# Hymba layer: windowed attention, state-space scan, gated MLP, adaptive normalisation

A Trainium2 kernel in Tile, and a series of changes to it. Each change is traced through the code, then its result is given.

The kernel carves nearly all of its on-chip data out of a few large tiles (`FR`, `FP`, `FA`, `WV`, `FB`, later `GR` and `GF`) with `view`, whose offsets count 256 fp32 values, and `Ring` hands out such views in rotation. Weights are loaded on the sync queue, most of them through `raw_ring`; those of the projections are split into high and low fp32r parts and multiplied by three TensorE passes in `mm3`, with PSUM banks taken from the four-slot tags "mm" and "sm". The phases, interleaved in part over the two halves of the tokens, are: modulated norm and projections, sliding-window attention, convolution and chunked scan, output projection with the first gate, then a gate-up/down MLP over six blocks of `FBLOCKS` with the second gate and the final norm. Dependencies between engines are tracked from the reads and writes of each tile in program order, so bytes that are reused too early are not refused inside one large tile; the later read simply sees the newer contents.

## The inputs

The reference program's inputs, by name, type and shape:

~~~text
x: float32 [1, 1024, 1024]
c: float32 [1, 1024]
ada_w: float32 [1, 1024, 6144]
ada_b: float32 [1, 6144]
norm1: float32 [1, 1024]
w_in: float32 [1, 1024, 2312]
conv_w: float32 [1, 4, 1024]
conv_b: float32 [1, 1024]
dt_bias: float32 [1, 8]
A_log: float32 [1, 8]
D_skip: float32 [1, 8]
sinks: float32 [1, 8]
attn_out_norm: float32 [1, 512]
ssm_out_norm: float32 [1, 512]
w_o: float32 [1, 1024, 1024]
norm2: float32 [1, 1024]
w_gate_up: float32 [1, 1024, 5632]
w_down: float32 [1, 2816, 1024]
rel_bias: float32 [32, 8]
final_norm: float32 [1024]
~~~

## The kernel

This version passes the check below.

~~~python
from contextlib import ExitStack
import concourse.bass as bass
import concourse.tile as tile
from concourse import mybir
from concourse._compat import with_exitstack
F32 = mybir.dt.float32
F32R = mybir.dt.float32r
AF = mybir.ActivationFunctionType
ALU = mybir.AluOpType
AX = mybir.AxisListType
PSUM = bass.MemoryType.PSUM
DRAM = bass.MemoryType.DRAM
P = 128
D = 1024
KT = 8
NF = 22
WARM = (16, 5)
EPS = 1e-6
NEG = -1e30
C_C, C_ADAB, C_N1, C_N2, C_AON, C_SON, C_CW, C_CB = 0, 8, 56, 64, 72, 76, 80, 112
K_ID, K_TRI, K_STR, K_ONE, K_SEL, K_OH, K_MASK = 0, 128, 256, 384, 512, 524, 908
K_N = 1292
FP_MISC = 1536
FR_N, FP_N, FA_N, FB_N, GR_N, GF_N = 109 * 256 + 128, FP_MISC + 3072, 70 * 256 + 8, 6480, 44 * 256, 50 * 256
FBLOCKS = [list(range(a, b)) for a, b in ((0, 4), (4, 6), (6, 10), (10, 14), (14, 18), (18, 22))]
@with_exitstack
def hymba_layer(ctx: ExitStack, tc: tile.TileContext, x, ada01, ada_rest, w_qk, w_vz, w_xbc,
                w_o, w_gu, w_dn, prm, bc, rel, adab_g, fnorm, cst, out):
    nc = tc.nc
    PS = ctx.enter_context(tc.tile_pool(name="ps", bufs=4, space=PSUM))
    DR = ctx.enter_context(tc.tile_pool(name="dr", bufs=1, space=DRAM))
    p_main = ctx.enter_context(tc.tile_pool(name="p_main", bufs=1))
    FR = p_main.tile([P, FR_N], F32R, name="FR")
    FP = p_main.tile([P, FP_N], F32, name="FP")
    def view(t, kb, shape):
        o, n = int(kb * 256), 1
        for d in shape:
            n *= d
        v = t[:, o:o + n]
        if len(shape) == 2:
            v = v.rearrange("p (a b) -> p a b", a=shape[0])
        elif len(shape) == 3:
            v = v.rearrange("p (a b c) -> p a b c", a=shape[0], b=shape[1])
        return v
    class Ring:
        def __init__(self, slots):
            self.slots, self.i = slots, 0
        def __call__(self, shape):
            t, kb = self.slots[self.i % len(self.slots)]
            self.i += 1
            return view(t, kb, shape)
    def ring_at(t, kb, size, n):
        return Ring([(t, kb + size * i) for i in range(n)])
    def dma(out, in_):
        tc.keep_in_program_order(nc.sync.dma_start(out, in_))
    def mm_bank(name):
        return PS.tile([P, 512], F32, tag="mm", bufs=4, name=name)
    def sm_bank(name):
        return PS.tile([P, 512], F32, tag="sm", bufs=4, name=name)
    def sub(out, a, b):
        nc.vector.tensor_tensor(out=out, in0=a, in1=b, op=ALU.subtract)
    def mul(out, a, b):
        nc.vector.tensor_tensor(out=out, in0=a, in1=b, op=ALU.mult)
    def add(out, a, b):
        nc.vector.tensor_tensor(out=out, in0=a, in1=b, op=ALU.add)
    def split(h, l, raw):
        nc.scalar.copy(h, raw)
        sub(l, raw, h.bitcast(F32))
    def mm3(ps, lh, ll, rh, rl, first, last):
        nc.tensor.matmul(ps, lhsT=lh, rhs=rh, start=first, stop=False)
        nc.tensor.matmul(ps, lhsT=lh, rhs=rl, start=False, stop=False)
        nc.tensor.matmul(ps, lhsT=ll, rhs=rh, start=False, stop=last)
    off = [0]
    def M(n):
        off[0] += n
        assert off[0] <= FP_MISC
        return FP[:, off[0] - n:off[0]]
    rings = {}
    def ring(shape, tag, bufs):
        n = 1
        for d in shape:
            n *= d
        if tag not in rings:
            rings[tag] = [[M(n) for _ in range(bufs)], 0]
        r = rings[tag]
        r[1] += 1
        ap = r[0][(r[1] - 1) % bufs]
        return ap if len(shape) == 1 else ap.rearrange("p (a b) -> p a b", a=shape[0])
    p_f1 = ExitStack()
    FA = p_f1.enter_context(tc.tile_pool(name="p_f1a", bufs=1)).tile([P, FA_N], F32, name="FA")
    p_w = tc.tile_pool(name="p_w", bufs=1)
    WV = p_w.__enter__().tile([P, 5 * 1296], F32R, name="WV")
    raw_ring = ring_at(FP, FP_MISC / 256, 4, 3)
    ws_ring = ring_at(FR, 80, 8, 3)
    xa_t = [view(FA, 4 * t, [D]) for t in range(8)]
    scale_ring = ring_at(FA, 52, 4, 3)
    shift_ring = Ring([(FA, 52), (FA, 10)])
    hf_ring = ring_at(FA, 48, 2, 2)
    gacc_ring = ring_at(FA, 66.03125, 1, 2)
    th_ring = ring_at(FA, 66.03125, 2, 2)
    sq_full = view(FR, 100, [D])
    kc = M(K_OH)
    pt = M(120)
    dma(pt, prm)
    nc.scalar.dma_start(kc, cst[:, 0:K_OH])
    bcb = M(32)
    ident, tri = kc[:, K_ID:K_ID + P], kc[:, K_TRI:K_TRI + P]
    strict, ones = kc[:, K_STR:K_STR + P], kc[:, K_ONE:K_ONE + P]
    mhalf = M(8)
    nc.vector.memset(mhalf, -0.5)
    def rstd_of(ss, n, name, count):
        r = ring([count], f"rstd{count}", 4)
        nc.vector.tensor_scalar(out=r, in0=ss, scalar1=1.0 / n, scalar2=EPS, op0=ALU.mult, op1=ALU.add)
        nc.gpsimd.tensor_tensor(out=r, in0=r, in1=mhalf[:, 0:count], op=ALU.pow)
        return r
    def load_norm_x(t):
        xt = xa_t[t]
        dma(xt, x[t * P:(t + 1) * P, :])
        return xt
    def norm_rows(xt, name):
        ss = ring([1], "ss1", 4)
        nc.scalar.activation(sq_full, xt, AF.Square, accum_out=ss)
        r = rstd_of(ss, D, "r_" + name, 1)
        nc.vector.tensor_scalar(out=xt, in0=xt, scalar1=r, scalar2=None, op0=ALU.mult)
    cond = M(8)
    th8 = M(8)
    nc.scalar.activation(th8, pt[:, C_C:C_C + 8], AF.Tanh, scale=0.5)
    nc.vector.scalar_tensor_tensor(out=cond, in0=th8, scalar=1.0, in1=pt[:, C_C:C_C + 8], op0=ALU.add, op1=ALU.mult)
    nc.vector.tensor_scalar(out=cond, in0=cond, scalar1=0.5, scalar2=None, op0=ALU.mult)
    sel = [kc[:, K_SEL + j:K_SEL + j + 1] for j in range(4)]
    delta = kc[:, K_SEL + 4:K_SEL + 12]
    dtb, dskip, sinkb = bcb[:, 0:8], bcb[:, 16:24], bcb[:, 24:32]
    sh1 = M(8)
    g1 = M(8)
    nb1, nb2 = M(8), M(8)
    for nb, nc_, sec in ((nb1, C_N1, 1), (nb2, C_N2, 4)):
        cb = C_ADAB + 8 * sec
        nc.vector.scalar_tensor_tensor(out=nb, in0=pt[:, cb:cb + 8], scalar=1.0, in1=pt[:, nc_:nc_ + 8], op0=ALU.add, op1=ALU.mult)
    def split_h(h, hf, copy):
        copy(h[:, 0], hf)
        sub(h[:, 1], hf, h[:, 0].bitcast(F32))
    def h_tile(h, xts, kt, g, sh, hf, name, banks, copy, fill=0):
        ps = banks("ps_" + name)
        for i in range(4):
            nc.tensor.transpose(ps[:, i * P:(i + 1) * P], xts[i][:, kt * P:(kt + 1) * P], ident)
            if fill:
                keep_warm(fill)
        if sh is None:
            nc.scalar.activation(hf, ps, AF.Copy, scale=g[:, kt:kt + 1])
        else:
            nc.scalar.activation(hf, ps, AF.Identity, scale=g[:, kt:kt + 1], bias=sh[:, kt:kt + 1])
        split_h(h, hf, copy)
    def wtiles(shape):
        n = 1
        for d in shape:
            n *= d
        raw = raw_ring(shape)
        hl = ws_ring([2, n])
        h, l = hl[:, 0], hl[:, 1]
        if len(shape) == 2:
            h, l = (v.rearrange("p (a b) -> p a b", a=shape[0]) for v in (h, l))
        return raw, h, l
    def load_w(src, shape):
        raw, h, l = wtiles(shape)
        dma(raw, src)
        split(h, l, raw)
        return h, l
    def ada_load(sec, kt, ring_):
        blk = ring_([8, P])
        dma(blk, ada01[sec, kt])
        return blk
    def ada_block(sec, kt, blk, dst, norm_col=0, nb=None):
        a = gacc_ring([2, P])
        for kk in range(8):
            j = kk % 2
            if kk < 2:
                nc.vector.tensor_scalar(out=a[:, j], in0=blk[:, kk], scalar1=cond[:, kk:kk + 1], scalar2=None, op0=ALU.mult)
            else:
                nc.vector.scalar_tensor_tensor(out=a[:, j], in0=blk[:, kk], scalar=cond[:, kk:kk + 1], in1=a[:, j], op0=ALU.mult, op1=ALU.add)
        add(a[:, 0], a[:, 0], a[:, 1])
        ps = mm_bank(f"ps_gv{sec}_{kt}")[:, 0:1]
        nc.tensor.matmul(ps, lhsT=a[:, 0], rhs=ones[:, 0:1], start=True, stop=True)
        k = slice(kt, kt + 1)
        if nb is None:
            add(dst[:, k], ps, pt[:, C_ADAB + 8 * sec + kt:C_ADAB + 8 * sec + kt + 1])
        else:
            nc.vector.tensor_scalar(out=dst[:, k], in0=ps, scalar1=pt[:, norm_col + kt:norm_col + kt + 1], scalar2=nb[:, k], op0=ALU.mult, op1=ALU.add)
    qkw = [view(FR, 80 + 5 * kt, [2, 640]) if kt < 4 else view(WV, 1296 / 256 * (kt - 3), [2, 640]) for kt in range(KT)]
    def scale_load(kt):
        blk = ada_load(1, kt, scale_ring)
        raw = raw_ring([640])
        dma(raw, w_qk[kt])
        return blk, raw
    def scale_step(kt, blk, raw):
        ada_block(1, kt, blk, g1, C_N1, nb1)
        split(qkw[kt][:, 0], qkw[kt][:, 1], raw)
    def qk_banks(half):
        return [sm_bank(f"qk{half}_{f}") for f in range(4)] + [mm_bank(f"qk{half}_4")]
    def qk_mm(acc, h, kt):
        for f in range(5):
            fs = slice(f * P, (f + 1) * P)
            mm3(acc[f], qkw[kt][:, 0, fs], qkw[kt][:, 1, fs], h[:, 0], h[:, 1], kt == 0, kt == KT - 1)
    hts = [[view(FR, 32 * half + 4 * kt, [2, 512]) for kt in range(KT)] for half in range(2)]
    qk = [view(FA, 56.03125, [5, 512]), view(FA, 0, [5, 512])]
    hfa = [view(FA, 32 + 2 * kt, [512]) for kt in range(KT)]
    def h0_tile(kt):
        h_tile(hts[0][kt], xa, kt, g1, None, hfa[kt], f"h0_{kt}", mm_bank, nc.scalar.copy)
    def shift_step(kt):
        ada_block(0, kt, ada_load(0, kt, shift_ring), sh1)
        k = slice(kt, kt + 1)
        nc.scalar.copy(shr[:, kt, 0:1], sh1[:, k])
        sub(shr[:, kt, 1:2], sh1[:, k], shr[:, kt, 0:1].bitcast(F32))
    def h1_tile(kt):
        h_tile(hts[1][kt], xb, kt, g1, sh1, hf_ring([512]), f"h1_{kt}", mm_bank, nc.scalar.copy)
    shr = view(FR, 108, [8, 2])
    warm = mm_bank("warm")
    def keep_warm(n):
        for i in range(n):
            nc.tensor.matmul(warm[:, 0:P], lhsT=ident, rhs=ident, start=True, stop=True)
    blk0 = ada_load(1, 0, scale_ring)
    xa = [load_norm_x(t) for t in range(4)]
    raw0 = raw_ring([640])
    dma(raw0, w_qk[0])
    keep_warm(WARM[0])
    ada_block(1, 0, blk0, g1, C_N1, nb1)
    for t in range(4):
        norm_rows(xa[t], f"xa{t}")
    acc5 = qk_banks(0)
    h_tile(hts[0][0], xa, 0, g1, None, hfa[0], "h0_0", mm_bank, nc.scalar.copy, WARM[1])
    split(qkw[0][:, 0], qkw[0][:, 1], raw0)
    scale_step(1, *scale_load(1))
    nc.scalar.dma_start(bcb, bc.partition_broadcast(P))
    for kt in range(KT):
        if kt == 4:
            xb = [load_norm_x(t) for t in range(4, 8)]
            for t in range(4):
                norm_rows(xb[t], f"xb{t}")
        if kt + 1 < KT:
            h0_tile(kt + 1)
        else:
            h1_tile(0)
        qk_mm(acc5, hts[0][kt], kt)
        if kt + 2 < KT:
            scale_step(kt + 2, *scale_load(kt + 2))
        else:
            shift_step(kt + 2 - KT)
    for f in range(5):
        nc.scalar.copy(qk[0][:, f], acc5[f])
    acc5 = qk_banks(1)
    for kt in range(KT):
        if kt + 1 < KT:
            h1_tile(kt + 1)
        qk_mm(acc5, hts[1][kt], kt)
        if kt + 2 < KT:
            shift_step(kt + 2)
        nc.scalar.activation(hfa[kt], hfa[kt], AF.Identity, bias=sh1[:, kt:kt + 1])
        split_h(hts[0][kt], hfa[kt], nc.scalar.copy)
    nc.vector.tensor_scalar(out=bcb[:, 16:24], in0=bcb[:, 16:24], scalar1=0.5, scalar2=None, op0=ALU.mult)
    aneg = M(8)
    nc.scalar.activation(aneg, bcb[:, 8:16], AF.Exp)
    nc.vector.tensor_scalar(out=aneg, in0=aneg, scalar1=-1.0, scalar2=None, op0=ALU.mult)
    aneg4 = M(32).rearrange("p (r h) -> p r h", r=4)
    for r in range(4):
        nc.vector.tensor_scalar(out=aneg4[:, r], in0=aneg, scalar1=1.0 if r < 2 else -1.0, scalar2=None, op0=ALU.mult)
    for f in range(5):
        nc.scalar.copy(qk[1][:, f], acc5[f])
    qkb = M(8)
    qkr = view(FA, 66.03125, [640])
    pss = [mm_bank(f"ps_qkb{e}") for e in range(2)]
    for kt in range(KT):
        for e in range(2):
            for j in range(2):
                nc.tensor.matmul(pss[e][0:2, 0:320], lhsT=shr[:, kt], rhs=qkw[kt][:, j, 320 * e:320 * e + 320], start=kt == 0 and j == 0, stop=kt == KT - 1 and j == 1)
    for e in range(2):
        nc.scalar.copy(qkr[0:2, 320 * e:320 * e + 320], pss[e][0:2, 0:320])
    ps = sm_bank("ps_qkbt")
    for f in range(5):
        nc.tensor.matmul(ps[:, f:f + 1], lhsT=qkr[0:2, f * P:(f + 1) * P], rhs=ones[0:2, 0:1], start=True, stop=True)
    nc.vector.tensor_copy(qkb[:, 0:5], ps[:, 0:5])
    for f in range(5):
        nc.vector.tensor_scalar(out=qk[0][:, f], in0=qk[0][:, f], scalar1=qkb[:, f:f + 1], scalar2=None, op0=ALU.add)
    wv = []
    for kt in range(KT):
        raw = raw_ring([648])
        dma(raw, w_vz[kt])
        w2 = view(WV, 1296 / 256 * (kt - 3), [2, 648]) if kt >= 3 else view(FR, 64 + 5.0625 * kt, [2, 648])
        h, l = w2[:, 0], w2[:, 1]
        split(h, l, raw)
        wv.append((h, l))
    v_sb = [view(FA, 10 + 0.5 * t, [P]) for t in range(8)]
    gz_ring = ring_at(FA, 32, 2, 2)
    gz_d = [DR.tile([P, 512], F32, tag=f"gzd{t}", name=f"gzd{t}") for t in range(8)]
    dtr = M(64).rearrange("p (a b) -> p a b", a=8)
    def vz_tile(t):
        hb, o = hts[t // 4], (t % 4) * P
        pa, pb = mm_bank(f"vza{t}"), mm_bank(f"vzb{t}")
        for half, ps in ((0, pa), (1, pb)):
            c = slice(324 * half, 324 * half + 324)
            for kt in range(KT):
                hh, hl = hb[kt][:, 0, o:o + P], hb[kt][:, 1, o:o + P]
                mm3(ps[:, 0:324], hh, hl, wv[kt][0][:, c], wv[kt][1][:, c], kt == 0, kt == KT - 1)
        nc.scalar.copy(v_sb[t], pa[:, 0:P])
        gz = gz_ring([512])
        for ps, a, b, o2 in ((pa, 128, 324, 0), (pb, 0, 316, 196)):
            n = b - a
            th = th_ring([512])
            nc.scalar.activation(th[:, 0:n], ps[:, a:b], AF.Tanh, scale=0.5)
            nc.vector.scalar_tensor_tensor(out=gz[:, o2:o2 + n], in0=th[:, 0:n], scalar=1.0, in1=ps[:, a:b], op0=ALU.add, op1=ALU.mult)
        add(dtr[:, t], pb[:, 316:324], dtb)
        nc.scalar.dma_start(gz_d[t], gz)
    def fm_tile(half, h, l, bank, kts=range(KT)):
        for kt in kts:
            mm3(bank, h[:, kt], l[:, kt], hts[half][kt][:, 0], hts[half][kt][:, 1], kt == 0, kt == KT - 1)
    for t in range(4):
        vz_tile(t)
    oh = view(FA, 44, [384])[0:32]
    nc.scalar.dma_start(oh, cst[0:32, K_OH:K_OH + 384])
    mk = view(FA, 45.5, [384])[0:8]
    nc.scalar.dma_start(mk, cst[0:8, K_MASK:K_MASK + 384])
    relt = M(8)[0:32]
    nc.scalar.dma_start(relt, rel)
    ps = sm_bank("ps_rel")
    nc.tensor.matmul(ps[0:8, 0:384], lhsT=relt, rhs=oh, start=True, stop=True)
    grow = view(FA, 52, [384])[0:8]
    nc.vector.scalar_tensor_tensor(out=grow, in0=ps[0:8, 0:384], scalar=8.0, in1=mk, op0=ALU.mult, op1=ALU.add)
    gd = DR.tile([8, 384], F32, tag="gd", name="gd")
    nc.scalar.dma_start(gd, grow)
    gr = DR.tile([P, 3072], F32, tag="gr", name="gr")
    nc.scalar.dma_start(gr, bass.AP(gd.tensor, gd.offset, [[0, P], [1, 3072]]))
    tb = view(FA, 36, [8, 256])
    nc.scalar.dma_start(tb, bass.AP(gr.tensor, gr.offset + 127, [[3071, P], [384, 8], [1, 256]]))
    def ada_row(sec, parts):
        n = D // len(parts)
        for kk in range(8):
            raw = raw_ring([D])
            dma(raw, ada_rest[sec - 2, kk])
            for i, a in enumerate(parts):
                r = raw[:, n * i:n * i + n]
                if kk == 0:
                    nc.vector.tensor_scalar(out=a, in0=r, scalar1=cond[:, 0:1], scalar2=None, op0=ALU.mult)
                else:
                    nc.vector.scalar_tensor_tensor(out=a, in0=r, scalar=cond[:, kk:kk + 1], in1=a, op0=ALU.mult, op1=ALU.add)
    def gate_row(sec, a):
        ada_row(sec, [a])
        row = raw_ring([D])[0:1]
        dma(row, adab_g[(sec - 2) // 3:(sec - 2) // 3 + 1])
        add(a[0:1], a[0:1], row)
    def gate(sec, g, a):
        for e in range(2):
            ps = sm_bank(f"psg{sec}_{e}")
            nc.tensor.matmul(ps, lhsT=ones, rhs=a[:, 512 * e:512 * e + 512], start=True, stop=True)
            nc.scalar.copy(g[e], ps)
    arow = view(FA, 16, [D])
    gate1 = [view(FA, 14, [512]), view(FA, 48, [512])]
    gate_row(2, arow)
    xw = [load_w(w_xbc[f], [KT, P]) for f in range(3)]
    for t in range(4, 8):
        vz_tile(t)
    gate(2, gate1, arow)
    p_w.__exit__(None, None, None)
    FB = p_f1.enter_context(tc.tile_pool(name="p_f1b", bufs=1)).tile([P, FB_N], F32, name="FB")
    mix = [[view(FR, 64, [2, 4, 512]), view(FR, 0, [2, 4, 512])], [view(FR, 16, [2, 4, 512]), view(FR, 32, [2, 4, 512])]]
    y_ring = ring_at(FA, 44, 2, 1)
    def mix_out(yn, t, part, name):
        m, o = mix[t // 4][part], (t % 4) * P
        ps = sm_bank("psm_" + name)
        for k in range(4):
            nc.tensor.transpose(ps[:, k * P:(k + 1) * P], yn[:, k * P:(k + 1) * P], ident)
        pv = ps.rearrange("p (k t) -> p k t", k=4)
        nc.scalar.copy(m[:, 0, :, o:o + P], pv)
        sub(m[:, 1, :, o:o + P], pv, m[:, 0, :, o:o + P].bitcast(F32))
    def attn(t):
        q, o = qk[t // 4], (t % 4) * P
        nk = 1 if t == 0 else 2
        ko = P if t == 0 else 0
        W = nk * P
        sc = view(FB, 0, [8, 256])
        st = ring([4, 8], "ast", 2)
        negm, ds, es, mx = (st[:, j] for j in range(4))
        for j in range(4):
            ps = sm_bank(f"pss{t}_{j}")
            g = j % 2
            rows = slice(64 * g, 64 * g + 64)
            ks = [(q, 512 // 4 * (t % 4 - nk + 1), W)] if t % 4 >= nk - 1 else [(qk[t // 4 - 1], 384, P), (q, 0, P)]
            for u in range(2):
                c = 256 * u
                for src, k0, n in ks:
                    nc.tensor.matmul(ps[:, c:c + n], lhsT=q[rows, 2 * (j // 2) + u, o:o + P], rhs=src[rows, 4, k0:k0 + n], start=True, stop=True)
                    c += n
            h0 = 4 * g + 2 * (j // 2)
            for h in (h0, h0 + 1):
                nc.vector.tensor_tensor_reduce(out=sc[:, h, ko:256], in0=ps[:, 256 * (h - h0):256 * (h - h0) + W], in1=tb[:, h, ko:256], scale=0.125,
                                               scalar=sinkb[:, h:h + 1], op0=ALU.add, op1=ALU.max, accum_out=mx[:, h:h + 1])
        sub(es, sinkb, mx)
        nc.vector.tensor_scalar(out=negm, in0=mx, scalar1=-1.0, scalar2=None, op0=ALU.mult)
        nc.scalar.activation(es, es, AF.Exp)
        for h in range(8):
            nc.scalar.activation(sc[:, h, ko:256], sc[:, h, ko:256], AF.Exp, bias=negm[:, h:h + 1], accum_out=ds[:, h:h + 1])
        add(ds, ds, es)
        nc.vector.reciprocal(out=ds, in_=ds)
        pT = view(FB, 8, [8, 2, P])
        per = 4 // nk
        for j in range(0, 8, per):
            ps = sm_bank(f"pst{t}_{j}")
            for a in range(per):
                for b in range(nk):
                    c = (a * nk + b) * P
                    nc.tensor.transpose(ps[:, c:c + P], sc[:, j + a, ko + b * P:ko + (b + 1) * P], ident)
            nc.scalar.copy(pT[:, j:j + per, 0:nk], ps.rearrange("p (a b q) -> p a b q", a=per, b=nk))
        py = sm_bank(f"psy{t}")
        for h in range(8):
            g = h // 4
            for b in range(nk):
                tk = t - nk + 1 + b
                nc.tensor.matmul(py[:, h * 64:(h + 1) * 64], lhsT=pT[:, h, b], rhs=v_sb[tk][:, 64 * g:64 * g + 64], start=(b == 0), stop=(b == nk - 1))
        y = y_ring([512])
        mul(y.rearrange("p (h d) -> p h d", h=8), py.rearrange("p (h d) -> p h d", h=8), ds.unsqueeze(2).to_broadcast([P, 8, 64]))
        ss = ring([1], "ss1", 4)
        nc.scalar.activation(view(FB, 14, [512]), y, AF.Square, accum_out=ss)
        r = rstd_of(ss, 512, f"ra{t}", 1)
        nc.scalar.activation(y, y, AF.Copy, scale=r)
        mix_out(y, t, 0, f"a{t}")
    halo = M(24).rearrange("p (a b) -> p a b", a=8)
    nc.vector.memset(halo, 0.0)
    xraw_ring = Ring([(FA, 52), (FA, 54.015625)])
    xbc_sb = [[view(FA, 16 + 2 * f, [512]) for f in range(8)],
              [view(FA, 56.03125 + 2 * f, [512]) for f in range(4)] + [view(FA, 46, [512]), view(FB, 18, [512]), view(FB, 20, [512]), view(FA, 64.03125, [512])]]
    def xbc_tile(half, f):
        h, l = xw[f] if half == 0 and f < len(xw) else load_w(w_xbc[f], [KT, P])
        ps = mm_bank(f"psx{half}_{f}")
        fm_tile(half, h, l, ps)
        rw = xraw_ring([515])
        nc.vector.tensor_copy(rw[:, 0:3], halo[:, f])
        nc.scalar.copy(rw[:, 3:515], ps)
        if half == 0:
            nc.vector.tensor_copy(halo[:, f], rw[:, 512:515])
        y = xbc_sb[half][f]
        cw = lambda k: pt[:, C_CW + 8 * k + f:C_CW + 8 * k + f + 1]
        nc.vector.tensor_scalar(out=y, in0=rw[:, 0:512], scalar1=cw(0), scalar2=pt[:, C_CB + f:C_CB + f + 1], op0=ALU.mult, op1=ALU.add)
        for k in range(1, 4):
            nc.vector.scalar_tensor_tensor(out=y, in0=rw[:, k:k + 512], scalar=cw(k), in1=y, op0=ALU.mult, op1=ALU.add)
        th = th_ring([512])
        nc.scalar.activation(th, y, AF.Tanh, scale=0.5)
        nc.vector.scalar_tensor_tensor(out=y, in0=th, scalar=1.0, in1=y, op0=ALU.add, op1=ALU.mult)
    state = view(FA, 50, [512])
    def ssd_prep(half):
        x_ = dtr[:, 4 * half:4 * half + 4].rearrange("p a b -> p (a b)")
        w = view(FB, 17, [6, 32])
        e, u, d, iz, ln, dt = (w[:, i] for i in range(6))
        nc.vector.scalar_tensor_tensor(out=e, in0=x_, scalar=-1.0, in1=x_, op0=ALU.mult, op1=ALU.max)
        nc.scalar.activation(e, e, AF.Exp, scale=-1.0)
        nc.vector.tensor_scalar(out=u, in0=e, scalar1=1.0, scalar2=None, op0=ALU.add)
        nc.scalar.activation(ln, u, AF.Ln)
        nc.vector.tensor_scalar(out=d, in0=u, scalar1=-1.0, scalar2=None, op0=ALU.add)
        nc.vector.tensor_scalar(out=iz, in0=d, scalar1=0.0, scalar2=None, op0=ALU.is_equal)
        add(ln, ln, iz)
        add(d, d, iz)
        nc.vector.reciprocal(out=d, in_=d)
        mul(ln, ln, d)
        mul(ln, ln, e)
        nc.vector.scalar_tensor_tensor(out=dt, in0=x_, scalar=0.0, in1=ln, op0=ALU.max, op1=ALU.add)
        s = ring([3, 32], "ssd_s", 2)
        dta, dth, dtd = s[:, 0], s[:, 1], s[:, 2]
        mul(dta.rearrange("p (a b) -> p a b", b=8), dt.rearrange("p (a b) -> p a b", b=8), aneg.unsqueeze(1).to_broadcast([P, 4, 8]))
        nc.vector.tensor_scalar(out=dth, in0=dt, scalar1=0.5, scalar2=None, op0=ALU.mult)
        ps = sm_bank(f"psc{half}")
        for i, m in enumerate((tri, ones, strict)):
            nc.tensor.matmul(ps[:, 32 * i:32 * i + 32], lhsT=m, rhs=dta, start=True, stop=True)
        ex = ring([3, 32], "ssd_e", 2)
        nc.scalar.activation(ex.rearrange("p a b -> p (a b)"), ps[:, 0:96], AF.Exp)
        nc.vector.tensor_scalar(out=ex[:, 0], in0=ex[:, 0], scalar1=0.5, scalar2=None, op0=ALU.mult)
        mul(dtd, dth, ex[:, 2])
        dta4 = view(FB, 16, [4, 32])
        mul(dta4.rearrange("p c (r h) -> p c r h", r=4), dt.rearrange("p (c h) -> p c h", h=8).unsqueeze(2).to_broadcast([P, 4, 4, 8]),
            aneg4.unsqueeze(1).to_broadcast([P, 4, 4, 8]))
        ps = sm_bank(f"pacs{half}")
        nc.tensor.matmul(ps[:, 0:P], lhsT=dta4.rearrange("p c q -> p (c q)"), rhs=tri, start=True, stop=True)
        zh = view(FR, 108, [P])
        nc.scalar.copy(zh, ps[:, 0:P])
        z = view(FB, 16.5, [P])
        nc.vector.tensor_scalar(out=z, in0=ps[:, 0:P], scalar1=sel[1], scalar2=None, op0=ALU.mult)
        nc.vector.scalar_tensor_tensor(out=z, in0=zh.bitcast(F32), scalar=sel[0], in1=z, op0=ALU.mult, op1=ALU.add)
        vt = view(FR, 108.5 + 0.5 * half, [P])
        nc.vector.tensor_scalar(out=vt, in0=z, scalar1=sel[3], scalar2=sel[2], op0=ALU.mult, op1=ALU.add)
        nc.vector.tensor_scalar(out=z, in0=z, scalar1=sel[2], scalar2=sel[3], op0=ALU.mult, op1=ALU.add)
        w2 = view(FR, 104, [8, P])
        mul(w2, z.unsqueeze(1).to_broadcast([P, 8, P]), delta.unsqueeze(2).to_broadcast([P, 8, P]))
        return s, ex, vt, w2
    def hd(ap):
        return ap.rearrange("p (h d) -> p h d", h=8)
    def bch(ap):
        return ap.unsqueeze(2).to_broadcast([P, 8, 64])
    def ssd_chunk(t, prep):
        s, ex, vt, w2 = prep
        half, o = t // 4, (t % 4) * P
        xb_, hs = xbc_sb[half], slice(8 * (t % 4), 8 * (t % 4) + 8)
        rows = slice(32 * (t % 4), 32 * (t % 4) + 32)
        E = view(FB, 0, [8, P])
        for j in range(2):
            ps = sm_bank(f"seg{t}_{j}")
            nc.tensor.matmul(ps, lhsT=vt[rows], rhs=w2[rows, 4 * j:4 * j + 4].rearrange("p h l -> p (h l)"), start=True, stop=True)
            e = E[:, 4 * j:4 * j + 4].rearrange("p h l -> p (h l)")
            nc.scalar.activation(e, ps, AF.Relu, scale=-1.0)
            nc.scalar.activation(e, e, AF.Exp, scale=-1.0)
        ps = sm_bank(f"cb{t}")
        for g in range(2):
            nc.tensor.matmul(ps[:, g * P:(g + 1) * P], lhsT=xb_[4 + g][:, o:o + P], rhs=xb_[6 + g][:, o:o + P], start=True, stop=True)
        for g in range(2):
            nc.tensor.transpose(ps[:, 256 + g * P:256 + (g + 1) * P], xb_[4 + g][:, o:o + P], ident)
        cb = view(FB, 4, [2, P])
        nc.vector.scalar_tensor_tensor(out=cb, in0=ps[:, 0:256].rearrange("p (g l) -> p g l", g=2), scalar=0.25, in1=tri.unsqueeze(1).to_broadcast([P, 2, P]), op0=ALU.mult, op1=ALU.mult)
        bt = view(FB, 5, [2, P])
        nc.scalar.activation(bt.rearrange("p g n -> p (g n)"), ps[:, 256:512], AF.Copy, scale=0.5)
        e4 = E.rearrange("p (g h) l -> p g h l", g=2)
        mul(e4, e4, cb.unsqueeze(2).to_broadcast([P, 2, 4, P]))
        ps = sm_bank(f"xst{t}")
        for f in range(4):
            nc.tensor.transpose(ps[:, f * P:(f + 1) * P], xb_[f][:, o:o + P], ident)
        xs = view(FB, 6, [3, 512])
        nc.scalar.copy(xs[:, 0], ps)
        mul(hd(xs[:, 1]), hd(xs[:, 0]), bch(s[:, 1, hs]))
        mul(hd(xs[:, 2]), hd(xs[:, 0]), bch(s[:, 2, hs]))
        nc.gpsimd.tensor_tensor(out=hd(xs[:, 0]), in0=hd(xs[:, 0]), in1=bch(dskip), op=ALU.mult)
        y = y_ring([512])
        if t > 0:
            ps = sm_bank(f"yoff{t}")
            for g in range(2):
                nc.tensor.matmul(ps[:, 256 * g:256 * g + 256], lhsT=xb_[6 + g][:, o:o + P], rhs=state[:, 256 * g:256 * g + 256], start=True, stop=True)
            mul(hd(y), hd(ps), bch(ex[:, 0, hs]))
            add(y, y, xs[:, 0])
        ps = sm_bank(f"ydg{t}")
        for h in range(8):
            nc.tensor.matmul(ps[:, 64 * h:64 * h + 64], lhsT=E[:, h], rhs=xs[:, 1, 64 * h:64 * h + 64], start=True, stop=True)
        add(y, ps, y if t > 0 else xs[:, 0])
        gz = gz_ring([512])
        nc.scalar.dma_start(gz, gz_d[t])
        mul(y, y, gz)
        if t < 7:
            ps = sm_bank(f"st{t}")
            for g in range(2):
                nc.tensor.matmul(ps[:, 256 * g:256 * g + 256], lhsT=bt[:, g], rhs=xs[:, 2, 256 * g:256 * g + 256], start=True, stop=True)
            if t == 0:
                nc.scalar.copy(state, ps)
            else:
                nc.gpsimd.tensor_tensor(out=hd(state), in0=hd(state), in1=bch(ex[:, 1, hs]), op=ALU.mult)
                add(state, state, ps)
        ss = ring([2], "ss2", 4)
        for g in range(2):
            nc.scalar.activation(view(FB, 12, [256]), y[:, 256 * g:256 * g + 256], AF.Square, accum_out=ss[:, g:g + 1])
        r = rstd_of(ss, 4 * 256, f"rs{t}", 2)
        for g in range(2):
            nc.vector.tensor_scalar(out=y[:, 256 * g:256 * g + 256], in0=y[:, 256 * g:256 * g + 256], scalar1=r[:, g:g + 1], scalar2=0.5, op0=ALU.mult, op1=ALU.mult)
        mix_out(y, t, 1, f"s{t}")
    sh2, g2 = M(8), M(8)
    def second_mod():
        gv2 = M(16)
        for j in range(4):
            ps = sm_bank(f"ps_gv2{j}")
            for k in range(4):
                nc.tensor.transpose(ps[:, k * P:(k + 1) * P], mod2[j // 2][j % 2][:, k * P:(k + 1) * P], ident)
            nc.vector.reduce_sum(out=gv2[:, 4 * j:4 * j + 4], in_=ps.rearrange("p (a b) -> p a b", a=4), axis=AX.X)
        add(sh2, gv2[:, 0:8], pt[:, C_ADAB + 24:C_ADAB + 32])
        mul(g2, gv2[:, 8:16], pt[:, C_N2:C_N2 + 8])
        add(g2, g2, nb2)
    mod2 = [[view(FB, 18, [512]), view(FB, 20, [512])], [view(FB, 22, [512]), view(FA, 46, [512])]]
    for t in range(4):
        attn(t)
        if t < 2:
            ada_row(3 + t, [view(FB, 18, [D])] if t == 0 else mod2[1])
    second_mod()
    for f in range(8):
        xbc_tile(0, f)
    prep = ssd_prep(0)
    for t in range(4):
        ssd_chunk(t, prep)
    for t in range(4, 8):
        attn(t)
    for f in range(8):
        xbc_tile(1, f)
    x1_d = [DR.tile([P, D], F32, tag=f"x1d{t}", name=f"x1d{t}") for t in range(8)]
    h2 = [[view(FR, 64 + 4 * k if k < 4 else 4 * k - 16, [2, 512]) for k in range(8)], [view(FR, 16 + 4 * k, [2, 512]) for k in range(8)]]
    wot_ring = Ring([(FA, 52), (FB, 22)])
    hf_ring = ring_at(FA, 66.03125, 2, 2)
    sq_full = view(FB, 12, [D])
    def out_proj(half):
        xr = []
        for t in range(4):
            r = view(FA, 16 + 4 * t, [D])
            dma(r, x[(4 * half + t) * P:(4 * half + t + 1) * P, :])
            xr.append(r)
        for e in range(2):
            banks = [mm_bank(f"wo{half}{e}{t}") for t in range(4)]
            for u in range(4):
                raw, h, l = wtiles([2, 512])
                dma(raw, w_o[e, u])
                for j in range(2):
                    nw = pt[:, C_AON + 2 * u + j:C_AON + 2 * u + j + 1]
                    nc.scalar.activation(h[:, j], raw[:, j], AF.Copy, scale=nw)
                    nc.vector.scalar_tensor_tensor(out=l[:, j], in0=raw[:, j], scalar=nw, in1=h[:, j].bitcast(F32), op0=ALU.mult, op1=ALU.subtract)
                for t in range(4):
                    m = mix[half][u // 2]
                    for j in range(2):
                        k = (2 * u + j) % 4
                        mm3(banks[t], m[:, 0, k, t * P:(t + 1) * P], m[:, 1, k, t * P:(t + 1) * P], h[:, j], l[:, j], u == 0 and j == 0, u == 3 and j == 1)
            for t in range(4):
                es = slice(512 * e, 512 * e + 512)
                tmp = wot_ring([512])
                mul(tmp, banks[t], gate1[e])
                add(xr[t][:, es], xr[t][:, es], tmp)
        return xr
    def second_norm(half, xr):
        for t in range(4):
            dma(x1_d[4 * half + t], xr[t])
        xn = []
        for t in range(4):
            ss = ring([1], "ss1", 4)
            nc.scalar.activation(sq_full, xr[t], AF.Square, accum_out=ss)
            r = rstd_of(ss, D, f"r2_{half}{t}", 1)
            n = xr[t]
            nc.vector.tensor_scalar(out=n, in0=xr[t], scalar1=r, scalar2=None, op0=ALU.mult)
            xn.append(n)
        for kt in range(KT):
            h_tile(h2[half][kt], xn, kt, g2, sh2, hf_ring([512]), f"h2{half}_{kt}", sm_bank, nc.vector.tensor_copy)
    act = {}
    def gate_up(f, half):
        pss = []
        for s in range(2):
            if (f, s) not in resident:
                resident[(f, s)] = load_w(w_gu[f + NF * s], [KT, P])
            h, l = resident[(f, s)]
            ps = mm_bank(f"psgu{f}{s}{half}")
            for kt in range(KT):
                t = h2[half][kt]
                mm3(ps, h[:, kt], l[:, kt], t[:, 0], t[:, 1], kt == 0, kt == KT - 1)
            pss.append(ps)
        ah = act_slot(f, half)
        act[f, half] = ah
        sg = rb["sg"]([512])
        nc.scalar.activation(sg, pss[0], AF.Silu)
        mul(sg, sg, pss[1])
        nc.scalar.copy(ah[:, 0], sg)
        sub(ah[:, 1], sg, ah[:, 0].bitcast(F32))
    resident = {}
    wdn = {}
    rb = {"sg": Ring([(FA, 36), (FA, 38)])}
    def act_slot(f, half):
        i = f % 4
        return view(FR, 48 + 4 * i, [2, 512]) if half == 0 else view(GR, 4 * i, [2, 512])
    def load_dn(fs, e, scaled=False):
        for f in fs:
            raw = rb["rawd"]([512])
            dma(raw, w_dn[f * P:(f + 1) * P, 512 * e:512 * e + 512])
            w = rb["wd"]([2, 512])
            if scaled:
                mul(raw, raw, gate2[:, 512 * e:512 * e + 512])
            split(w[:, 0], w[:, 1], raw)
            wdn[f, e] = w
    def down_tile(fs, t, e, name):
        ps = mm_bank(name)
        for i, f in enumerate(fs):
            w = wdn[f, e]
            a, o = act[f, t // 4], (t % 4) * P
            mm3(ps, a[:, 0, o:o + P], a[:, 1, o:o + P], w[:, 0], w[:, 1], i == 0, i == len(fs) - 1)
        return ps
    prep = ssd_prep(1)
    xr = out_proj(0)
    second_norm(0, xr)
    for t in range(4, 8):
        ssd_chunk(t, prep)
    for f in FBLOCKS[0][0:2]:
        gate_up(f, 0)
    xr = out_proj(1)
    for f in FBLOCKS[0][2:4]:
        gate_up(f, 0)
    pre = {(f, s): load_w(w_gu[f + NF * s], [KT, P]) for f, s in ((0, 0), (0, 1), (1, 0))}
    second_norm(1, xr)
    p_f1.close()
    p_g = ctx.enter_context(tc.tile_pool(name="p_g", bufs=1))
    GR = p_g.tile([P, GR_N], F32R, name="GR")
    GF = p_g.tile([P, GF_N], F32, name="GF")
    rb["sg"] = ring_at(GF, 38, 2, 2)
    rb["rawd"] = ring_at(GF, 32, 2, 3)
    rb["wd"] = Ring([(FR, 104)] + [(GR, 16 + 4 * i) for i in range(7)])
    x1_ring = raw_ring
    yacc = [view(GF, 4 * t, [D]) for t in range(8)]
    resident = {}
    resident.update(pre)
    for f in FBLOCKS[0]:
        gate_up(f, 1)
    gate2 = None
    for b, fs in enumerate(FBLOCKS):
        if b > 0:
            for f in fs:
                gate_up(f, 0)
                gate_up(f, 1)
        if b == len(FBLOCKS) - 2:
            gate2 = view(GF, 42, [D])
            gate_row(5, view(GF, 46, [D]))
            gate(5, [gate2[:, 0:512], gate2[:, 512:1024]], view(GF, 46, [D]))
            fnb = view(GF, 46, [D])
            dma(fnb, fnorm.partition_broadcast(P))
        if b < len(FBLOCKS) - 1:
            for e in range(2):
                load_dn(fs, e)
                for t in range(8):
                    ps = down_tile(fs, t, e, f"dn{b}{e}{t}")
                    es = slice(512 * e, 512 * e + 512)
                    if b == 0:
                        nc.scalar.copy(yacc[t][:, es], ps)
                    else:
                        add(yacc[t][:, es], yacc[t][:, es], ps)
        else:
            for t in range(8):
                x1 = x1_ring([D])
                dma(x1, x1_d[t])
                mul(yacc[t], yacc[t], gate2)
                add(yacc[t], yacc[t], x1)
            load_dn(fs, 0, True)
            load_dn(fs, 1, True)
            for t in range(8):
                ss = ring([2], "ss2", 4)
                for e in range(2):
                    ps = down_tile(fs, t, e, f"dn{b}{e}{t}")
                    es = slice(512 * e, 512 * e + 512)
                    ya = yacc[t][:, es]
                    add(ya, ya, ps)
                    nc.scalar.activation(rb["sg"]([512]), ya, AF.Square, accum_out=ss[:, e:e + 1])
                s1 = ring([1], "ss1", 4)
                add(s1, ss[:, 0:1], ss[:, 1:2])
                r = rstd_of(s1, D, f"rf{t}", 1)
                nc.vector.scalar_tensor_tensor(out=yacc[t], in0=yacc[t], scalar=r, in1=fnb, op0=ALU.mult, op1=ALU.mult)
                dma(out[t * P:(t + 1) * P, :], yacc[t])
def _constants():
    import numpy as np
    k = np.zeros((P, K_N), np.float32)
    i = np.arange(P)
    k[:, K_ID:K_ID + P] = np.eye(P)
    k[:, K_TRI:K_TRI + P] = i[:, None] <= i[None, :]
    k[:, K_STR:K_STR + P] = i[:, None] > i[None, :]
    k[:, K_ONE:K_ONE + P] = 1.0
    r = (i // 8) % 4
    k[:, K_SEL] = np.where(r % 2 == 0, 1.0, -1.0)
    k[:, K_SEL + 1] = r % 2
    k[:, K_SEL + 2] = r < 2
    k[:, K_SEL + 3] = r >= 2
    k[:, K_SEL + 4:K_SEL + 12] = (i % 8)[:, None] == np.arange(8)[None, :]
    dist = 255 - np.arange(384)
    n = np.maximum(dist, 0)
    large = 16 + (np.log(np.maximum(n, 1) / 16) / np.log(128 / 16) * 16).astype(np.int32)
    bucket = np.where(n < 16, n, np.minimum(large, 31)).astype(np.int32)
    ok = (dist >= 0) & (dist < 128)
    k[0:32, K_OH:K_OH + 384] = (np.arange(32)[:, None] == bucket[None, :]) & ok[None, :]
    k[0:8, K_MASK:K_MASK + 384] = np.where(ok, 0.0, NEG)[None, :]
    return k
def _layout(inputs):
    import numpy as np
    a = {k: np.asarray(v) for k, v in inputs.items()}
    o = {}
    o["x"] = a["x"].reshape(1024, D)
    ada = a["ada_w"][0].reshape(8, P, 6, 8, P)
    o["ada01"] = ada[:, :, 0:2].transpose(2, 3, 1, 0, 4)
    o["ada_rest"] = a["ada_w"][0].reshape(8, P, 6, D)[:, :, 2:].transpose(2, 0, 1, 3)
    w = a["w_in"][0]
    q = w[:, 0:512].reshape(D, 2, 4, 64).transpose(0, 2, 1, 3).reshape(D, 512)
    o["w_qk"] = np.concatenate([q, w[:, 512:640]], 1).reshape(8, P, 640)
    o["w_vz"] = np.concatenate([w[:, 640:1280], w[:, 2304:2312]], 1).reshape(8, P, 648)
    o["w_xbc"] = w[:, 1280:2304].reshape(8, P, 8, P).transpose(2, 1, 0, 3)
    o["w_o"] = a["w_o"][0].reshape(4, 2, P, 2, 512).transpose(3, 0, 2, 1, 4)
    o["w_gu"] = a["w_gate_up"][0].reshape(8, P, 44, P).transpose(2, 1, 0, 3)
    o["w_dn"] = a["w_down"][0]
    o["prm"] = np.concatenate([a[k].reshape(-1, P) for k in
                               ("c", "ada_b", "norm1", "norm2", "attn_out_norm", "ssm_out_norm", "conv_w", "conv_b")], 0).T
    o["bc"] = np.concatenate([a[k].reshape(-1) for k in ("dt_bias", "A_log", "D_skip", "sinks")])
    o["rel"] = a["rel_bias"]
    o["adab_g"] = a["ada_b"].reshape(6, D)[[2, 5]]
    o["fnorm"] = a["final_norm"]
    o["cst"] = _constants()
    return {k: np.ascontiguousarray(v) for k, v in o.items()}
def kernel(**inputs):
    import concourse.bacc as bacc
    from concourse.bass_utils import run_bass_kernel_spmd
    arrays = _layout(inputs)
    nc = bacc.Bacc("TRN2", target_bir_lowering=False, num_devices=1, dynamic_dma_scratch_size=1024)
    args = [nc.dram_tensor(f"in_{k}", v.shape, mybir.dt.from_np(v.dtype), kind="ExternalInput").ap() for k, v in arrays.items()]
    args.append(nc.dram_tensor("out", (1024, D), F32, kind="ExternalOutput").ap())
    with tile.TileContext(nc) as tc:
        hymba_layer(tc, *args)
    r = run_bass_kernel_spmd(nc, [{f"in_{k}": v for k, v in arrays.items()}], core_ids=[0])
    return r.results[0]["out"].reshape(1, 1024, D)
~~~

## The check

Each version is built for the chip and then run in the instruction-level simulator with its race detector on. The run must end, and the outputs must be finite and agree with the reference within bounds. A version can fail by a data race (a PSUM bank conflict among them), a semaphore race, a deadlock, NaN or inf, wrong values, a read of memory that it has not written, or a refusal by the build. The simulator fills memory that was never written with NaN and refuses most reads of bytes that still belong to an earlier tile. Tile gives a tile its slot at its first write; tiles of one tag take their slots in the order in which the code first writes them, while other ready work may be reordered; a deadlock over slots is found when the kernel is built.

## Change 1, to the kernel above

This one passes the check and is taken as given; a later change starts from it.

~~~diff
--- before.py
+++ after.py
@@ -14,6 +14,8 @@
 D = 1024
 KT = 8
 NF = 22
+MOD_ROWS = (3, 3, 3, 3, 2, 2, 0, 0)
+GATE2 = (2, 0)
 WARM = (16, 5)
 EPS = 1e-6
 NEG = -1e30
~~~

## Change 2, on top of change 1

~~~diff
--- before.py
+++ after.py
@@ -14,7 +14,6 @@
 D = 1024
 KT = 8
 NF = 22
-MOD_ROWS = (3, 3, 3, 3, 2, 2, 0, 0)
 GATE2 = (2, 0)
 WARM = (16, 5)
 EPS = 1e-6
@@ -331,9 +330,9 @@
     nc.scalar.dma_start(gr, bass.AP(gd.tensor, gd.offset, [[0, P], [1, 3072]]))
     tb = view(FA, 36, [8, 256])
     nc.scalar.dma_start(tb, bass.AP(gr.tensor, gr.offset + 127, [[3071, P], [384, 8], [1, 256]]))
-    def ada_row(sec, parts):
+    def ada_row(sec, parts, kks=range(8)):
         n = D // len(parts)
-        for kk in range(8):
+        for kk in kks:
             raw = raw_ring([D])
             dma(raw, ada_rest[sec - 2, kk])
             for i, a in enumerate(parts):
@@ -342,11 +341,6 @@
                     nc.vector.tensor_scalar(out=a, in0=r, scalar1=cond[:, 0:1], scalar2=None, op0=ALU.mult)
                 else:
                     nc.vector.scalar_tensor_tensor(out=a, in0=r, scalar=cond[:, kk:kk + 1], in1=a, op0=ALU.mult, op1=ALU.add)
-    def gate_row(sec, a):
-        ada_row(sec, [a])
-        row = raw_ring([D])[0:1]
-        dma(row, adab_g[(sec - 2) // 3:(sec - 2) // 3 + 1])
-        add(a[0:1], a[0:1], row)
     def gate(sec, g, a):
         for e in range(2):
             ps = sm_bank(f"psg{sec}_{e}")
@@ -354,7 +348,10 @@
             nc.scalar.copy(g[e], ps)
     arow = view(FA, 16, [D])
     gate1 = [view(FA, 14, [512]), view(FA, 48, [512])]
-    gate_row(2, arow)
+    ada_row(2, [arow])
+    brow = raw_ring([D])[0:1]
+    dma(brow, adab_g[0:1])
+    add(arow[0:1], arow[0:1], brow)
     xw = [load_w(w_xbc[f], [KT, P]) for f in range(3)]
     for t in range(4, 8):
         vz_tile(t)
@@ -695,15 +692,12 @@
             for f in fs:
                 gate_up(f, 0)
                 gate_up(f, 1)
-        if b == len(FBLOCKS) - 2:
-            gate2 = view(GF, 42, [D])
-            gate_row(5, view(GF, 46, [D]))
-            gate(5, [gate2[:, 0:512], gate2[:, 512:1024]], view(GF, 46, [D]))
-            fnb = view(GF, 46, [D])
-            dma(fnb, fnorm.partition_broadcast(P))
         if b < len(FBLOCKS) - 1:
             for e in range(2):
                 load_dn(fs, e)
+                if (b, e) == GATE2:
+                    grow2, gate2 = view(GF, 46, [D]), view(GF, 42, [D])
+                    dma(gate2[0:1], adab_g[1:2])
                 for t in range(8):
                     ps = down_tile(fs, t, e, f"dn{b}{e}{t}")
                     es = slice(512 * e, 512 * e + 512)
@@ -711,7 +705,14 @@
                         nc.scalar.copy(yacc[t][:, es], ps)
                     else:
                         add(yacc[t][:, es], yacc[t][:, es], ps)
+                    if (b, e) == GATE2:
+                        ada_row(5, [grow2], [t])
+                if (b, e) == GATE2:
+                    add(grow2[0:1], grow2[0:1], gate2[0:1])
+                    gate(5, [gate2[:, 0:512], gate2[:, 512:1024]], grow2)
         else:
+            fnb = grow2
+            dma(fnb, fnorm.partition_broadcast(P))
             for t in range(8):
                 x1 = x1_ring([D])
                 dma(x1, x1_d[t])
~~~

The change inlines `gate_row`, spreads the second gate's `ada_row` over block 2's down tiles, stages its bias in `gate2[0:1]`, and loads `fnb` in the last block. Two things are to be checked: whether `grow2` holds all eight rows and the bias before `gate` overwrites `gate2`, and whether `grow2` and `gate2` overlap no live part of `GF` until their last reads.

`ada_row(5, [grow2], [t])` stands in `for t in range(8)` at b = 2, e = 0, so `kk` runs 0 to 7. The `kk == 0` call initialises `grow2` and seven calls accumulate. `dma(gate2[0:1], adab_g[1:2])` fills partition 0 of `gate2`, and `add(grow2[0:1], grow2[0:1], gate2[0:1])` reads only that partition after the loop. `gate` comes next, and its copies into `gate2` are tracked behind that read. For the first gate, `brow` takes its ring slot after the eight rows and is added before `load_w` takes another.

In `GF`, `yacc` covers 0–32, `rawd` 32–38, `sg` 38–42, `gate2` 42–46 and `grow2` 46–50, which is exactly `GF_N`. Before `fnb`, nothing else shares their bytes. `gate2` is read in block 5 by `mul(yacc[t], yacc[t], gate2)` and by the scaled `load_dn`. `grow2` is last read as the matmul operand in block 2, and `fnb = grow2` is loaded only in block 5, so the reuse overwrites dead data.

Verdict: it passes the check.

Result: the version passed the check.

## Change 3, on top of change 2

~~~diff
--- before.py
+++ after.py
@@ -14,6 +14,8 @@
 D = 1024
 KT = 8
 NF = 22
+XNB = ((0, 4, 36, 40), (0, 4, 36, 40))
+MOD_ROWS = (3, 3, 3, 3, 2, 2, 0, 0)
 GATE2 = (2, 0)
 WARM = (16, 5)
 EPS = 1e-6
@@ -109,9 +111,9 @@
     strict, ones = kc[:, K_STR:K_STR + P], kc[:, K_ONE:K_ONE + P]
     mhalf = M(8)
     nc.vector.memset(mhalf, -0.5)
-    def rstd_of(ss, n, name, count):
+    def rstd_of(ss, n, name, count, eps=EPS):
         r = ring([count], f"rstd{count}", 4)
-        nc.vector.tensor_scalar(out=r, in0=ss, scalar1=1.0 / n, scalar2=EPS, op0=ALU.mult, op1=ALU.add)
+        nc.vector.tensor_scalar(out=r, in0=ss, scalar1=1.0 / n, scalar2=eps, op0=ALU.mult, op1=ALU.add)
         nc.gpsimd.tensor_tensor(out=r, in0=r, in1=mhalf[:, 0:count], op=ALU.pow)
         return r
     def load_norm_x(t):
@@ -435,8 +437,8 @@
             nc.vector.tensor_copy(halo[:, f], rw[:, 512:515])
         y = xbc_sb[half][f]
         cw = lambda k: pt[:, C_CW + 8 * k + f:C_CW + 8 * k + f + 1]
-        nc.vector.tensor_scalar(out=y, in0=rw[:, 0:512], scalar1=cw(0), scalar2=pt[:, C_CB + f:C_CB + f + 1], op0=ALU.mult, op1=ALU.add)
-        for k in range(1, 4):
+        nc.scalar.activation(y, ps, AF.Identity, scale=cw(3), bias=pt[:, C_CB + f:C_CB + f + 1])
+        for k in range(3):
             nc.vector.scalar_tensor_tensor(out=y, in0=rw[:, k:k + 512], scalar=cw(k), in1=y, op0=ALU.mult, op1=ALU.add)
         th = th_ring([512])
         nc.scalar.activation(th, y, AF.Tanh, scale=0.5)
@@ -546,9 +548,9 @@
         ss = ring([2], "ss2", 4)
         for g in range(2):
             nc.scalar.activation(view(FB, 12, [256]), y[:, 256 * g:256 * g + 256], AF.Square, accum_out=ss[:, g:g + 1])
-        r = rstd_of(ss, 4 * 256, f"rs{t}", 2)
+        r = rstd_of(ss, 256, f"rs{t}", 2, 4 * EPS)
         for g in range(2):
-            nc.vector.tensor_scalar(out=y[:, 256 * g:256 * g + 256], in0=y[:, 256 * g:256 * g + 256], scalar1=r[:, g:g + 1], scalar2=0.5, op0=ALU.mult, op1=ALU.mult)
+            nc.scalar.activation(y[:, 256 * g:256 * g + 256], y[:, 256 * g:256 * g + 256], AF.Copy, scale=r[:, g:g + 1])
         mix_out(y, t, 1, f"s{t}")
     sh2, g2 = M(8), M(8)
     def second_mod():
@@ -564,11 +566,13 @@
     mod2 = [[view(FB, 18, [512]), view(FB, 20, [512])], [view(FB, 22, [512]), view(FA, 46, [512])]]
     for t in range(4):
         attn(t)
-        if t < 2:
-            ada_row(3 + t, [view(FB, 18, [D])] if t == 0 else mod2[1])
-    second_mod()
+    rows = [(3 + r // 8, r % 8) for r in range(16)]
     for f in range(8):
         xbc_tile(0, f)
+        for _ in range(MOD_ROWS[f]):
+            sec, kk = rows.pop(0)
+            ada_row(sec, [view(FB, 18, [D])] if sec == 3 else mod2[1], [kk])
+    second_mod()
     prep = ssd_prep(0)
     for t in range(4):
         ssd_chunk(t, prep)
@@ -580,13 +584,15 @@
     h2 = [[view(FR, 64 + 4 * k if k < 4 else 4 * k - 16, [2, 512]) for k in range(8)], [view(FR, 16 + 4 * k, [2, 512]) for k in range(8)]]
     wot_ring = Ring([(FA, 52), (FB, 22)])
     hf_ring = ring_at(FA, 66.03125, 2, 2)
-    sq_full = view(FB, 12, [D])
+    sq_half = view(FB, 12, [512])
+    xn_buf = [[view(FA, kb, [D]) for kb in kbs] for kbs in XNB]
     def out_proj(half):
         xr = []
         for t in range(4):
             r = view(FA, 16 + 4 * t, [D])
             dma(r, x[(4 * half + t) * P:(4 * half + t + 1) * P, :])
             xr.append(r)
+        ss = [ring([2], "ss_n", 4) for t in range(4)]
         for e in range(2):
             banks = [mm_bank(f"wo{half}{e}{t}") for t in range(4)]
             for u in range(4):
@@ -606,17 +612,19 @@
                 tmp = wot_ring([512])
                 mul(tmp, banks[t], gate1[e])
                 add(xr[t][:, es], xr[t][:, es], tmp)
-        return xr
-    def second_norm(half, xr):
-        for t in range(4):
-            dma(x1_d[4 * half + t], xr[t])
+                nc.scalar.activation(sq_half, xr[t][:, es], AF.Square, accum_out=ss[t][:, e:e + 1])
+        return xr, ss
+    def second_norm(half, xr, ss):
         xn = []
         for t in range(4):
-            ss = ring([1], "ss1", 4)
-            nc.scalar.activation(sq_full, xr[t], AF.Square, accum_out=ss)
-            r = rstd_of(ss, D, f"r2_{half}{t}", 1)
-            n = xr[t]
-            nc.vector.tensor_scalar(out=n, in0=xr[t], scalar1=r, scalar2=None, op0=ALU.mult)
+            s1 = ring([1], "ss1", 4)
+            add(s1, ss[t][:, 0:1], ss[t][:, 1:2])
+            r = rstd_of(s1, D, f"r2_{half}{t}", 1)
+            n = xn_buf[half][t]
+            for e in range(2):
+                es = slice(512 * e, 512 * e + 512)
+                nc.vector.tensor_scalar(out=n[:, es], in0=xr[t][:, es], scalar1=r, scalar2=None, op0=ALU.mult)
+            dma(x1_d[4 * half + t], xr[t])
             xn.append(n)
         for kt in range(KT):
             h_tile(h2[half][kt], xn, kt, g2, sh2, hf_ring([512]), f"h2{half}_{kt}", sm_bank, nc.vector.tensor_copy)
@@ -641,7 +649,7 @@
         sub(ah[:, 1], sg, ah[:, 0].bitcast(F32))
     resident = {}
     wdn = {}
-    rb = {"sg": Ring([(FA, 36), (FA, 38)])}
+    rb = {"sg": Ring([(FA, 10), (FA, 12)])}
     def act_slot(f, half):
         i = f % 4
         return view(FR, 48 + 4 * i, [2, 512]) if half == 0 else view(GR, 4 * i, [2, 512])
@@ -662,17 +670,21 @@
             mm3(ps, a[:, 0, o:o + P], a[:, 1, o:o + P], w[:, 0], w[:, 1], i == 0, i == len(fs) - 1)
         return ps
     prep = ssd_prep(1)
-    xr = out_proj(0)
-    second_norm(0, xr)
+    xr, ss = out_proj(0)
+    for t in range(4, 4):
+        ssd_chunk(t, prep)
+    second_norm(0, xr, ss)
+    for t in range(8, 8):
+        attn(t)
     for t in range(4, 8):
         ssd_chunk(t, prep)
-    for f in FBLOCKS[0][0:2]:
+    for f in FBLOCKS[0][0:3]:
         gate_up(f, 0)
-    xr = out_proj(1)
-    for f in FBLOCKS[0][2:4]:
+    xr, ss = out_proj(1)
+    for f in FBLOCKS[0][3:4]:
         gate_up(f, 0)
     pre = {(f, s): load_w(w_gu[f + NF * s], [KT, P]) for f, s in ((0, 0), (0, 1), (1, 0))}
-    second_norm(1, xr)
+    second_norm(1, xr, ss)
     p_f1.close()
     p_g = ctx.enter_context(tc.tile_pool(name="p_g", bufs=1))
     GR = p_g.tile([P, GR_N], F32R, name="GR")
~~~

The change spreads modulation rows over `xbc_tile`, starts the convolution from PSUM, folds a factor into `rstd_of`, gives `second_norm` separate `xn_buf` outputs, and moves `sg` and one `gate_up`. Two things are to be checked: whether the `FA` ranges of `xn_buf` and `sg` hold no live data when written, and whether `mod2` is complete and undisturbed when `second_mod` reads it.

`xn_buf` covers `FA` 0–8 and 36–44, and `sg` now covers 10–14. The owners just before are `qk[1]` (0–10), `tb` (36–44) and `v_sb` (10–14), all read in `attn`, whose last call precedes `xbc_tile(1, f)` and `out_proj(0)`. What stays live lies elsewhere: `gate1` 14–16 and 48–50, `xr` 16–32, `gz_ring` 32–36, `y_ring` 44–46, `state` 50–52, `xbc_sb[1]` 46–48 and from 56.03. The second half rewrites `xn_buf` behind the first half's tracked transposes. `xr` stays unnormalised, as `dma(x1_d[4 * half + t], xr[t])` needs. The moved `gate_up(2, 0)` leaves its result in `FR` 56–60, which `out_proj(1)` does not touch.

`MOD_ROWS` sums to 16, so `rows` empties in order, each section starting at `kk` 0. `mod2` covers `FB` 18–24 and `FA` 46–48. `xbc_tile(0, f)` writes `FA` 16–32, 52–56.03 and 66.03–70.03 there, and `second_mod()` follows the loop. `mod2`'s bytes are reused only later, by `xbc_tile(1, f)` and by `wot_ring` in `out_proj`.

In `ssd_chunk`, (ss/256 + 4·EPS)^-0.5 equals 0.5·(ss/1024 + EPS)^-0.5, so the folded factor is exact in algebra. The convolution still counts each of its four taps once.

Verdict: it passes the check.

Result: the version passed the check.

## Change 4, on top of change 2

~~~diff
--- before.py
+++ after.py
@@ -435,8 +435,8 @@
             nc.vector.tensor_copy(halo[:, f], rw[:, 512:515])
         y = xbc_sb[half][f]
         cw = lambda k: pt[:, C_CW + 8 * k + f:C_CW + 8 * k + f + 1]
-        nc.vector.tensor_scalar(out=y, in0=rw[:, 0:512], scalar1=cw(0), scalar2=pt[:, C_CB + f:C_CB + f + 1], op0=ALU.mult, op1=ALU.add)
-        for k in range(1, 4):
+        nc.scalar.activation(y, ps, AF.Identity, scale=cw(3), bias=pt[:, C_CB + f:C_CB + f + 1])
+        for k in range(3):
             nc.vector.scalar_tensor_tensor(out=y, in0=rw[:, k:k + 512], scalar=cw(k), in1=y, op0=ALU.mult, op1=ALU.add)
         th = th_ring([512])
         nc.scalar.activation(th, y, AF.Tanh, scale=0.5)
~~~

The change starts each convolution in `xbc_tile` with a ScalarE activation on `ps` using `cw(3)` and the bias, then adds taps 0 to 2 from `rw`. Two things are to be checked: whether `ps` equals the `rw[:, 3:515]` window so that all four taps count once, and whether `ps` keeps its `mm` bank until its second ScalarE read.

`nc.scalar.copy(rw[:, 3:515], ps)` places the 512 columns of `ps` at offset 3 of `rw`, behind the three `halo` columns. Tap k uses the window `rw[:, k:k + 512]`, so tap 3's window is `rw[:, 3:515]`, the values of `ps` themselves. The Trainium skill's page "ScalarE: Activation LUTs" gives an ACTIVATE as `func(scale * in + bias)` with per-partition pointers allowed; with `AF.Identity` the first line writes cw(3)·ps plus the bias. `for k in range(3)` then adds taps 0, 1 and 2 in place. Four taps and one bias are each counted once, and VectorE's read of `y` is tracked behind the ScalarE write.

`ps` comes from `mm_bank`, tag "mm" with 4 slots, and each `xbc_tile` call takes one. Its readers are now two ScalarE instructions, the copy and the activation, both after `fm_tile`'s last matmul. A slot is released only after every accessor of its tile, the second read included, so the next bank in that slot is written after it. The `halo` update reads `rw`, which is still filled.

Verdict: it passes the check.

Result: the version passed the check.

## Change 5, on top of change 2

~~~diff
--- before.py
+++ after.py
@@ -14,6 +14,7 @@
 D = 1024
 KT = 8
 NF = 22
+MOD_ROWS = (3, 3, 3, 3, 2, 2, 0, 0)
 GATE2 = (2, 0)
 WARM = (16, 5)
 EPS = 1e-6
@@ -348,9 +349,9 @@
             nc.scalar.copy(g[e], ps)
     arow = view(FA, 16, [D])
     gate1 = [view(FA, 14, [512]), view(FA, 48, [512])]
-    ada_row(2, [arow])
     brow = raw_ring([D])[0:1]
     dma(brow, adab_g[0:1])
+    ada_row(2, [arow])
     add(arow[0:1], arow[0:1], brow)
     xw = [load_w(w_xbc[f], [KT, P]) for f in range(3)]
     for t in range(4, 8):
@@ -435,8 +436,8 @@
             nc.vector.tensor_copy(halo[:, f], rw[:, 512:515])
         y = xbc_sb[half][f]
         cw = lambda k: pt[:, C_CW + 8 * k + f:C_CW + 8 * k + f + 1]
-        nc.vector.tensor_scalar(out=y, in0=rw[:, 0:512], scalar1=cw(0), scalar2=pt[:, C_CB + f:C_CB + f + 1], op0=ALU.mult, op1=ALU.add)
-        for k in range(1, 4):
+        nc.scalar.activation(y, ps, AF.Identity, scale=cw(3), bias=pt[:, C_CB + f:C_CB + f + 1])
+        for k in range(3):
             nc.vector.scalar_tensor_tensor(out=y, in0=rw[:, k:k + 512], scalar=cw(k), in1=y, op0=ALU.mult, op1=ALU.add)
         th = th_ring([512])
         nc.scalar.activation(th, y, AF.Tanh, scale=0.5)
@@ -564,11 +565,13 @@
     mod2 = [[view(FB, 18, [512]), view(FB, 20, [512])], [view(FB, 22, [512]), view(FA, 46, [512])]]
     for t in range(4):
         attn(t)
-        if t < 2:
-            ada_row(3 + t, [view(FB, 18, [D])] if t == 0 else mod2[1])
-    second_mod()
+    rows = [(3 + r // 8, r % 8) for r in range(16)]
     for f in range(8):
         xbc_tile(0, f)
+        for _ in range(MOD_ROWS[f]):
+            sec, kk = rows.pop(0)
+            ada_row(sec, [view(FB, 18, [D])] if sec == 3 else mod2[1], [kk])
+    second_mod()
     prep = ssd_prep(0)
     for t in range(4):
         ssd_chunk(t, prep)
~~~

The change loads `brow` before `ada_row(2, [arow])`, starts the convolution in `xbc_tile` from `ps`, and spreads the modulation rows over the first eight `xbc_tile` calls by `MOD_ROWS`. Two things are to be checked: whether all sixteen rows reach `mod2` intact before `second_mod` reads it, and whether `brow` still holds `adab_g[0:1]` when it is added to `arow`.

`MOD_ROWS` sums to 3·4 + 2·2 = 16, and `rows` lists section 3 with `kk` 0–7, then section 4 with `kk` 0–7. `mod2` covers `FB` 18–24 and `FA` 46–48, while `xbc_tile(0, f)` writes `FA` 16–32, 52–56.03 and 66.03–70.03. `second_mod()` stands after the loop, and those bytes are reused only later, in `xbc_tile(1, f)` and by `wot_ring` in `out_proj`. The sixteen rows arrive intact. The convolution also holds: `ps` equals `rw[:, 3:515]`, and taps 0 to 2 follow.

`brow` takes a turn of `raw_ring`, which has 3 slots, and loads `adab_g[0:1]` into partition 0. `ada_row(2, [arow])` then takes eight turns. Counting `brow` as turn n, `kk` 2 is turn n + 3 and `kk` 5 is turn n + 6, both in `brow`'s slot, and each load covers 128 partitions of 1024 floats.

`add(arow[0:1], arow[0:1], brow)` is written after both, so it reads partition 0 of `ada_rest[0, 5]`. The views share tile `FP`, so the read is legal. `gate1` carries a weight row in place of its bias, and `mul(tmp, banks[t], gate1[e])` spreads it to every token.

Verdict: it gives wrong values.

Result: the version gave wrong values.

~~~text
output 0 (1, 1024, 1024): relative error 1.065e-01 (under 2e-2 is asked for); farthest at (0, 25, 543): 96.86817932128906 for 319.7923583984375
~~~
